# A change to a kernel

A Trainium2 kernel in Tile. Each change is traced through the code before it is run; then its result is given, and at the end why.

## The inputs

From the reference program:

~~~python
D_MODEL = 1024
BATCH = 1
SEQ = 1024
DEPTH = 2
N_MIXERS = 4
RMS_EPS = 1e-6
NEG = -1e30
D_FF = -(-(8 * D_MODEL) // (3 * 256)) * 256
HEAD_DIM = 64
ATT_HEADS = D_MODEL // HEAD_DIM
ROPE_DIM = HEAD_DIM // 4
ROPE_THETA = 500000.0
S5_GROUP = 16
S5_GROUPS = D_MODEL // S5_GROUP
S5_STATE = 64
S5_DT_MIN = 1e-3
S5_DT_MAX = 1e-1
DIL_PATTERNS = ((128, 1), (512, 4), (2048, 16))
DIL_BLOCK = 128
HGRN_HEAD_DIM = 128
HGRN_HEADS = D_MODEL // HGRN_HEAD_DIM
HGRN_CHUNK = 64
MOBA_BLOCK = 256
MOBA_TOPK = 3
MOBA_Q_CHUNK = 32
kernel_name = "hybrid_s5_dilated_hgrn2_moba_trunk"
~~~

The reference program's inputs, by name, type and shape:

~~~text
x: float32 [1, 1024, 1024]
positions: int32 [1, 1024]
norm_mix: float32 [2, 1024]
norm_ffn: float32 [2, 1024]
norm_final: float32 [1024]
s5_a_re: float32 [1, 64, 64]
s5_a_im: float32 [1, 64, 64]
s5_log_dt: float32 [1, 64]
s5_b_re: float32 [1, 64, 64, 16]
s5_b_im: float32 [1, 64, 64, 16]
s5_c_re: float32 [1, 64, 16, 64]
s5_c_im: float32 [1, 64, 16, 64]
s5_d: float32 [1, 1024]
s5_w_glu: float32 [1, 1024, 2048]
s5_b_glu: float32 [1, 2048]
dil_w_qkv: float32 [1, 1024, 3072]
dil_w_o: float32 [1, 1024, 1024]
hgrn_w_in: float32 [0, 1024, 4096]
hgrn_lower_bound: float32 [2, 1024]
hgrn_norm: float32 [0, 128]
hgrn_w_o: float32 [0, 1024, 1024]
moba_w_qkv: float32 [0, 1024, 3072]
moba_w_o: float32 [0, 1024, 1024]
ffn_w_gate_up: float32 [2, 1024, 5632]
ffn_w_down: float32 [2, 2816, 1024]
~~~

## The kernel

This version passes the check below. Parts that the changes do not touch are left out, as marked.

~~~python
import math
from contextlib import ExitStack
import numpy as np
import concourse.bass as bass
import concourse.tile as tile
from concourse import mybir
F32 = mybir.dt.float32
F32R = mybir.dt.float32r
I32 = mybir.dt.int32
AF = mybir.ActivationFunctionType
ALU = mybir.AluOpType
PSUM = bass.MemoryType.PSUM
DRAM = bass.MemoryType.DRAM
D = 1024
S = 1024
NT = 8
DFF = 2816
NF = DFF // 128
HEADS = 16
EPS = 1e-6
NEG = -1e30
MAGIC = 12582912.0
# ... lines 23 to 28 left out
PI_SAFE = 3.1415925
ROPE_THETA = 500000.0
def shape_constants():
    ident = np.eye(128, dtype=np.float32)
    i16 = np.tile(np.eye(16, dtype=np.float32), (8, 1))
    p = np.arange(128)[:, None]
    u = np.arange(1024)[None, :]
    delta = p + 896 - u
    c = ((delta >= 0) & (delta <= 128)).astype(np.float64)
# ... lines 38 to 40 left out
    inv = (np.float32(ROPE_THETA) ** (-np.arange(0, 16, 2, dtype=np.float32) / np.float32(16))).astype(np.float32)
    inv = np.broadcast_to(inv[None, :], (128, 8)).copy()
    return {"ident": ident, "i16": i16, "lc": lc, "inv": inv}
def trunk(tc, a, out, dbg=None):
    nc = tc.nc
    V, A, G, T = nc.vector, nc.scalar, nc.gpsimd, nc.tensor
    top = ExitStack()
    const = top.enter_context(tc.tile_pool(name="const", bufs=1))
    wpool = top.enter_context(tc.tile_pool(name="wpool", bufs=3))
    big = top.enter_context(tc.tile_pool(name="big", bufs=32))
    t2p = top.enter_context(tc.tile_pool(name="t2p", bufs=5))
    cnt = [0]
    def uid(s):
        cnt[0] += 1
        return f"{s}_{cnt[0]}"
    def B4(name, dt=F32, shape=(128, 1024)):
        return big.tile(list(shape), dt, tag="b4", name=uid(name))
    def T2(name, dt=F32, shape=(128, 512)):
        return t2p.tile(list(shape), dt, tag="t2", name=uid(name))
    def dump(name, ap):
        if dbg is not None and name in dbg:
            nc.sync.dma_start(dbg[name], ap)
    def copy(o, i):
        A.activation(o, i, AF.Copy)
    ident = const.tile([128, 128], F32, name="ident")
    nc.sync.dma_start(ident, a["ident"])
    vec = const.tile([128, 56], F32, name="vec")
    ones_c = const.tile([128, 1], F32, name="ones_c")
    V.memset(ones_c, 1.0 / D)
    mhalf = const.tile([128, 8], F32, name="mhalf")
    V.memset(mhalf, -0.5)
    halfpi = const.tile([128, 1], F32, name="halfpi")
    V.memset(halfpi, math.pi / 2)
    def load_w(src, g=None, view=(8, 128)):
        raw = wpool.tile([128, 1024], F32, tag="raw", name=uid("wraw"), bufs=2)
        hi = whl.tile([128, 1024], F32R, tag="whi", name=uid("whi"), bufs=3)
        lo = whl.tile([128, 1024], F32R, tag="wlo", name=uid("wlo"), bufs=3)
        for dst, s in src:
            nc.sync.dma_start(dst(raw), s)
        if g is not None:
            r3 = raw.rearrange("p (k c) -> p k c", k=view[0])
            G.tensor_tensor(r3, r3, g.unsqueeze(2).to_broadcast([128, view[0], view[1]]), op=ALU.mult)
        copy(hi, raw)
        V.tensor_sub(lo, raw, hi.bitcast(F32))
        return hi, lo
    def w_cols(w, c0):
        return [(lambda r: r.rearrange("p (k c) -> p k c", k=8),
                 w[:, c0:c0 + 128].rearrange("(k p) c -> p k c", p=128))]
    def w_rows(w, k):
        return [(lambda r: r, w[k * 128:(k + 1) * 128, :])]
    def mm3(ps, lh, ll, rh, rl, first, last):
        T.matmul(ps, lh, rh, start=first, stop=False)
        T.matmul(ps, lh, rl, start=False, stop=False)
        T.matmul(ps, ll, rh, start=False, stop=last)
    def sincos(pool, shape, theta, tag):
        n = pool.tile(shape, F32, name=tag + "_n")
        V.tensor_scalar(n, theta, 1.0 / (2 * math.pi), MAGIC, op0=ALU.mult, op1=ALU.add)
        V.tensor_scalar(n, n, MAGIC, None, op0=ALU.subtract)
# ... lines 99 to 102 left out
        co = pool.tile(shape, F32, name=tag + "_c")
        si = pool.tile(shape, F32, name=tag + "_s")
        A.activation(si, theta, AF.Sin)
        A.activation(co, n, AF.Sin, bias=halfpi, scale=-1.0)
        return co, si
    def exp_acc(pool, shape, x, tag):
        n = pool.tile(shape, F32, name=tag + "_n")
        r = pool.tile(shape, F32, name=tag + "_r")
        q = pool.tile(shape, F32, name=tag + "_q")
        e = pool.tile(shape, I32, name=tag + "_e")
        V.tensor_scalar(r, x, -87.0, 88.0, op0=ALU.max, op1=ALU.min)
        V.tensor_scalar(n, r, LOG2E, MAGIC, op0=ALU.mult, op1=ALU.add)
        V.tensor_scalar(n, n, MAGIC, None, op0=ALU.subtract)
        V.scalar_tensor_tensor(r, n, -LN2_HI, r, op0=ALU.mult, op1=ALU.add)
        V.scalar_tensor_tensor(r, n, -LN2_LO, r, op0=ALU.mult, op1=ALU.add)
        V.tensor_scalar(e, n, 127.0, 8388608.0, op0=ALU.add, op1=ALU.mult)
        V.tensor_scalar(q, r, 1.0 / 5040, None, op0=ALU.mult)
        for cst in (1.0 / 720, 1.0 / 120, 1.0 / 24, 1.0 / 6, 0.5, 1.0):
            V.scalar_tensor_tensor(q, q, cst, r, op0=ALU.add, op1=ALU.mult)
        o = pool.tile(shape, F32, name=tag + "_o")
        V.scalar_tensor_tensor(o, q, 1.0, e.bitcast(F32), op0=ALU.add, op1=ALU.mult)
        return o
    s5 = ExitStack()
    s5b = s5.enter_context(tc.tile_pool(name="s5b", bufs=6))
    def SB(name, dt=F32, shape=(128, 1024)):
        return s5b.tile(list(shape), dt, tag="s5b", name=uid(name))
    sm = s5.enter_context(tc.tile_pool(name="sm", bufs=1))
    kp = s5.enter_context(tc.tile_pool(name="kp", bufs=1))
    ptr = s5.enter_context(tc.tile_pool(name="ptr", bufs=4, space=PSUM))
    pey = s5.enter_context(tc.tile_pool(name="pey", bufs=2, space=PSUM))
    dram = s5.enter_context(tc.tile_pool(name="scr", bufs=1, space=DRAM))
    def PT(name):
        return ptr.tile([128, 512], F32, tag="ptr", name=uid(name))
    st = sm.tile([32, 2, 128], F32, name="st")
    ldt = sm.tile([32, 2], F32, name="ldt")
    ldx = sm.tile([32, 2, 64], F32, name="ldx")
    vst = sm.tile([56, 128], F32, name="vst")
# ... lines 140 to 147 left out
    i16 = sm.tile([128, 16], F32, name="i16")
    A.dma_start(i16, a["i16"])
    bt = B4("bt", shape=(128, 2, 32, 16))
    craw = B4("craw", shape=(128, 2, 4, 2, 64))
    gb = T2("gb", shape=(128, 32, 16))
    for ri, nm in ((0, "s5_b_re"), (1, "s5_b_im")):
        A.dma_start(bt[:, ri], a[nm][0].rearrange("(q e) p c -> (e p) q c", e=2))
    for e in range(2):
        gsrc = a["norm_mix"][0].rearrange("(q e c) -> e q c", e=2, c=16)[e]
        A.dma_start(gb[64 * e:64 * e + 64], gsrc.unsqueeze(0).to_broadcast([64, 32, 16]))
    for ri, nm in ((0, "s5_c_re"), (1, "s5_c_im")):
        for b in range(4):
            for e in range(2):
                cs = a[nm][0].rearrange("(b q e) c p -> b e q c p", b=4, e=2)[b, e]
                A.dma_start(craw[:, ri, b, e], cs)
    X = []
    ss = sm.tile([128, 8], F32, name="ss")
    xv = a["x"][0].rearrange("(m j) d -> j m d", j=8)
    for j in range(8):
        xj = B4(f"x{j}")
        nc.sync.dma_start(xj, xv[j])
        X.append(xj)
        junk = B4("junk")
        A.activation(junk, xj, AF.Square, accum_out=ss[:, j:j + 1])
    V.tensor_scalar(ss, ss, 1.0 / D, EPS, op0=ALU.mult, op1=ALU.add)
    rs0 = sm.tile([128, 8], F32, name="rs0")
    G.tensor_tensor(rs0, ss, mhalf, op=ALU.pow)
    V.tensor_copy(ldx, ldt.unsqueeze(2).to_broadcast([32, 2, 64]))
    pp = PT("pp")
    T.transpose(pp[:, 0:32], st[:, 0], ident[:32, :32])
    T.transpose(pp[:, 32:64], st[:, 1], ident[:32, :32])
    T.transpose(pp[:, 64:96], ldx.rearrange("q e p -> q (e p)"), ident[:32, :32])
    T.transpose(pp[:, 96:152], vst, ident[:56, :56])
    lam = sm.tile([128, 3, 32], F32, name="lam")
    V.tensor_copy(lam.rearrange("p a q -> p (a q)"), pp[:, 0:96])
    copy(vec, pp[:, 96:152])
    bglu, g_mix1, g_ffn, dsk, g_mix0 = vec[:, 0:16], vec[:, 16:24], (vec[:, 24:32], vec[:, 32:40]), vec[:, 40:48], vec[:, 48:56]
    dt_ = exp_acc(sm, [128, 32], lam[:, 2], "edt")
    xe = sm.tile([128, 2, 32], F32, name="xe")
    V.tensor_mul(xe[:, 0], lam[:, 0], dt_)
    V.tensor_scalar(xe[:, 1], xe[:, 0], 8.0, None, op0=ALU.mult)
    ang = sm.tile([128, 8, 32], F32, name="ang")
    V.tensor_mul(ang[:, 0], lam[:, 1], dt_)
    n0 = sm.tile([128, 32], F32, name="n0")
    V.tensor_scalar(n0, ang[:, 0], 1.0 / (2 * math.pi), MAGIC, op0=ALU.mult, op1=ALU.add)
    V.tensor_scalar(n0, n0, MAGIC, None, op0=ALU.subtract)
# ... lines 194 to 198 left out
    mag = exp_acc(sm, [128, 2, 32], xe, "emag")
    pw = sm.tile([128, 2, 9, 32], F32, name="pw")
# ... lines 201 to 204 left out
    fr = sm.tile([128, 2, 32], F32, name="fr")
    ft = sm.tile([128, 3, 32], F32, name="ft")
# ... lines 207 to 218 left out
    bb = B4("bb", shape=(128, 2, 32, 16))
    btm = B4("btm", shape=(128, 2, 32, 16))
    V.tensor_mul(bt, bt, gb.unsqueeze(1).to_broadcast([128, 2, 32, 16]))
    def bc16(ap):
        return ap.unsqueeze(2).to_broadcast([128, 32, 16])
# ... lines 224 to 229 left out
    pt = sm.tile([128, 2, 4, 32], F32, name="pt")
# ... lines 231 to 234 left out
        dst = pw[:, :, lo_ + 1:lo_ + 1 + n]
# ... lines 236 to 241 left out
    pwr = sm.tile([128, 2, 8, 32], F32, name="pwr")
    for j in range(8):
        G.tensor_copy(pwr[:, :, j], pw[:, :, 8 - j])
    ct = B4("ct", shape=(128, 2, 32, 16))
    for ri in range(2):
# ... lines 247 to 250 left out
    tabs = [[B4(f"tab{ri}{h}", shape=(128, 16, 64)) for h in range(2)] for ri in range(2)]
    seam = sm.tile([128, 2, 2, 32], F32, name="seam")
    for h in range(2):
        tcs, tsn = tabs[0][h], tabs[1][h]
        qs = slice(16 * h, 16 * h + 16)
# ... lines 256 to 259 left out
        for k in range(1, 6):
# ... lines 261 to 268 left out
            V.tensor_mul(t2[:, :, :n], tcs[:, :, 0:n], wi)
            G.tensor_sub(tcs[:, :, n:2 * n], tcs[:, :, n:2 * n], t1[:, :, :n])
            G.tensor_add(tsn[:, :, n:2 * n], tsn[:, :, n:2 * n], t2[:, :, :n])
    V.tensor_mul(seam[:, 0, 0], mag[:, 1], wc[:, 7])
    V.tensor_copy(seam[:, 0, 1], seam[:, 0, 0])
    V.tensor_mul(seam[:, 1, 1], mag[:, 1], ws[:, 7])
    V.tensor_scalar(seam[:, 1, 0], seam[:, 1, 1], -1.0, None, op0=ALU.mult)
    dg = sm.tile([128, 8], F32, name="dg")
    V.tensor_mul(dg, dsk, g_mix0)
    rho = [sm.tile([128, 2, 4, 64], F32, name=f"rho{i}") for i in range(2)]
    bbd = [sm.tile([128, 2, 4, 32], F32, name=f"bbd{i}") for i in range(2)]
    kbuf = [sm.tile([128, 256], F32, name=f"kbuf{i}") for i in range(2)]
    sst = [sm.tile([128, 2, 4, 129], F32, name=f"sst{i}") for i in range(2)]
    for i in range(2):
        G.memset(rho[i], 0.0)
        G.memset(bbd[i], 0.0)
        G.memset(kbuf[i], 0.0)
        G.memset(sst[i], 0.0)
    scr = dram.tile([8, 128, 256], F32, name="scr")
    xts = top.enter_context(tc.tile_pool(name="xts", bufs=1, space=DRAM)).tile([8, 128, 1024], F32, name="xts")
    ZH, ZL = [], []
    for t in range(NT):
        qs = slice(4 * t, 4 * t + 4)
        pb = t % 2
        xt = B4(f"xT{t}")
        for hf in range(2):
            p = PT("pxT")
            for jj in range(4):
                T.transpose(p[:, jj * 128:(jj + 1) * 128], X[4 * hf + jj][:, 128 * t:128 * t + 128], ident)
            copy(xt[:, 512 * hf:512 * hf + 512], p)
        nc.sync.dma_start(xts[t], xt)
        u = SB("u", shape=(128, 8, 8, 16))
        for j in range(8):
            A.activation(u[:, :, j], X[j][:, 128 * t:128 * t + 128].rearrange("m (g c) -> m g c", c=16),
                         AF.Copy, scale=rs0[:, j:j + 1])
        U = SB("U", shape=(128, 8, 128))
        for hf in range(2):
            p = PT("pU")
            for gg in range(4):
                T.transpose(p[:, gg * 128:(gg + 1) * 128], u[:, 4 * hf + gg].rearrange("m j c -> m (j c)"), ident)
            copy(U[:, 4 * hf:4 * hf + 4].rearrange("p g m -> p (g m)"), p)
        def apw(tab, ri):
            return tab[:, ri, 0:8, qs].rearrange("p d q -> p q d").unsqueeze(3).to_broadcast([128, 4, 8, 16])
        def abc(tab, ri):
            return tab[:, ri, qs].unsqueeze(2).to_broadcast([128, 4, 8, 16])
        def cprod(dst, tab, mat, nm):
            m2 = SB(nm + "m", shape=(128, 2, 4, 8, 16))
            V.tensor_mul(dst[:, 0], apw(tab, 0), abc(mat, 0))
            V.tensor_mul(m2[:, 0], apw(tab, 1), abc(mat, 1))
            V.tensor_mul(dst[:, 1], apw(tab, 0), abc(mat, 1))
            V.tensor_mul(m2[:, 1], apw(tab, 1), abc(mat, 0))
            G.tensor_sub(dst[:, 0], dst[:, 0], m2[:, 0])
            G.tensor_add(dst[:, 1], dst[:, 1], m2[:, 1])
        P = SB("P", shape=(128, 2, 4, 8, 16))
        cprod(P, pwr, bb, "P")
        P0 = SB("P0", shape=(128, 2, 4, 128))
        for ri in range(2):
            p = PT("pP")
            for q in range(4):
                T.transpose(p[:, q * 128:(q + 1) * 128], P[:, ri, q].rearrange("p j c -> p (j c)"), ident)
            copy(P0[:, ri].rearrange("p q x -> p (q x)"), p)
        E = pey.tile([128, 2, 4, 128], F32, tag="ey", name=uid("E"))
        for ri in range(2):
            for q in range(4):
                for e in range(2):
                    T.matmul(E[64 * e:64 * e + 64, ri, q], P0[:, ri, q, 64 * e:64 * e + 64], U[:, 2 * q + e],
                             start=True, stop=True)
        tcs = tabs[0][t // 4][:, 4 * (t % 4):4 * (t % 4) + 4].unsqueeze(2).to_broadcast([128, 4, 2, 64])
        tsn = tabs[1][t // 4][:, 4 * (t % 4):4 * (t % 4) + 4].unsqueeze(2).to_broadcast([128, 4, 2, 64])
        R = B4("R", shape=(128, 2, 2, 4, 64))
        R2 = B4("R2", shape=(128, 2, 2, 4, 64))
        def ev(ri):
            return E[:, ri].rearrange("p q (s m) -> p q s m", s=2)
        def rv(tl, ri):
            return tl[:, :, ri].rearrange("p s q m -> p q s m")
        V.tensor_mul(rv(R, 0), ev(0), tcs)
        V.tensor_mul(rv(R2, 0), ev(1), tsn)
        V.tensor_mul(rv(R, 1), ev(1), tcs)
        V.tensor_mul(rv(R2, 1), ev(0), tsn)
        G.tensor_add(R[:, :, 0], R[:, :, 0], R2[:, :, 0])
        G.tensor_sub(R[:, :, 1], R[:, :, 1], R2[:, :, 1])
        copy(rho[pb][:, :, :, 1:64],
             mag[:, 1, qs].unsqueeze(1).unsqueeze(3).to_broadcast([128, 2, 4, 63]))
        W = B4("W", shape=(128, 2, 2, 4, 64))
        rflat = rho[pb].rearrange("p r q m -> p (r q m)")
        V.tensor_tensor_scan(W[:, 0].rearrange("p r q m -> p (r q m)"), rflat,
                             R[:, 0].rearrange("p r q m -> p (r q m)"), 0.0, ALU.mult, ALU.add)
        sx = kp.tile([128, 2, 2, 4, 1], F32, tag="sx", name=uid("sx"), bufs=2)
        V.tensor_mul(sx[:, 0], W[:, 0, :, :, 63:64], seam[:, 0, :, qs].unsqueeze(3))
        for ri in range(2):
            V.tensor_mul(sx[:, 1, ri], W[:, 0, 1 - ri, :, 63:64], seam[:, 1, ri, qs].unsqueeze(2))
        V.tensor_add(sx[:, 0], sx[:, 0], sx[:, 1])
        V.tensor_add(R[:, 1, :, :, 0:1], R[:, 1, :, :, 0:1], sx[:, 0])
        V.tensor_tensor_scan(W[:, 1].rearrange("p r q m -> p (r q m)"), rflat,
                             R[:, 1].rearrange("p r q m -> p (r q m)"), 0.0, ALU.mult, ALU.add)
        sd = sst[pb]
        R3 = B4("R3", shape=(128, 2, 4, 2, 64))
        def wv(ri):
            return W[:, :, ri].rearrange("p s q m -> p q s m")
        def sv(ri):
            return sd[:, ri, :, 1:129].rearrange("p q (s m) -> p q s m", s=2)
        V.tensor_mul(sv(0), wv(0), tcs)
        V.tensor_mul(R3[:, 0], wv(1), tsn)
        V.tensor_mul(sv(1), wv(1), tcs)
        V.tensor_mul(R3[:, 1], wv(0), tsn)
        G.tensor_sub(sd[:, 0, :, 1:129], sd[:, 0, :, 1:129], R3[:, 0].rearrange("p q s m -> p q (s m)"))
        G.tensor_add(sd[:, 1, :, 1:129], sd[:, 1, :, 1:129], R3[:, 1].rearrange("p q s m -> p q (s m)"))
        GG = B4("GG", shape=(128, 2, 4, 8, 16))
        m2 = B4("Gm", shape=(128, 2, 4, 8, 16))
        nct = kp.tile([128, 4, 16], F32, tag="nct", name=uid("nct"), bufs=2)
        V.tensor_scalar(nct, ct[:, 1, qs], -1.0, None, op0=ALU.mult)
        ncb = nct.unsqueeze(2).to_broadcast([128, 4, 8, 16])
        V.tensor_mul(GG[:, 0], apw(pw, 0), abc(ct, 0))
        V.tensor_mul(m2[:, 0], apw(pw, 1), abc(ct, 1))
        V.tensor_mul(GG[:, 1], apw(pw, 0), ncb)
        V.tensor_mul(m2[:, 1], apw(pw, 1), abc(ct, 0))
        G.tensor_sub(GG, GG, m2)
        for e in range(2):
            copy(bbd[pb][64 * e:64 * e + 64, :, :, 16 * e:16 * e + 16], bb[64 * e:64 * e + 64, :, qs])
        pk = PT("pk")
        for q in range(4):
            for ri in range(2):
                T.matmul(pk[32 * q:32 * q + 32, 0:128], bbd[pb][:, ri, q], GG[:, ri, q].rearrange("p d c -> p (d c)"),
                         start=(ri == 0), stop=(ri == 1))
        copy(kbuf[pb][:, 128:256], pk[:, 0:128])
        V.scalar_tensor_tensor(kbuf[pb][:, 128:144], i16, dg[:, t:t + 1], kbuf[pb][:, 128:144], op0=ALU.mult, op1=ALU.add)
        nc.sync.dma_start(scr[t], kbuf[pb])
        T0 = B4("T0", shape=(128, 8, 128))
        sview = scr[t].rearrange("(g c) w -> c g w", c=16)
        for j in range(8):
            nc.sync.dma_start(T0[16 * j:16 * j + 16], sview[:, :, 128 - 16 * j:256 - 16 * j])
        Y = pey.tile([128, 2, 4, 128], F32, tag="ey", name=uid("Y"))
        for e in range(2):
            for q in range(4):
                T.matmul(Y[:, e, q], U[:, 2 * q + e], T0[:, 2 * q + e], start=True, stop=False)
                for ri in range(2):
                    T.matmul(Y[:, e, q], sd[64 * e:64 * e + 64, ri, q, 0:128],
                             GG[64 * e:64 * e + 64, ri, q].rearrange("p d c -> p (d c)"),
                             start=False, stop=(ri == 1))
        Z = B4("Z", shape=(128, 8, 4, 2, 16))
        for e in range(2):
            A.activation(Z[:, :, :, e].rearrange("m i q c -> m q i c"),
                         Y[:, e].rearrange("m q (i c) -> m q i c", c=16), AF.Gelu_apprx_tanh)
        zh, zl = B4(f"zh{t}", F32R), B4(f"zl{t}", F32R)
        for hf in range(2):
            p = PT("pZ")
            for ii in range(4):
                T.transpose(p[:, ii * 128:(ii + 1) * 128], Z[:, 4 * hf + ii].rearrange("m q e c -> m (q e c)"), ident)
            cs = slice(512 * hf, 512 * hf + 512)
            copy(zh[:, cs], p)
            V.tensor_sub(zl[:, cs], p, zh[:, cs].bitcast(F32))
        ZH.append(zh)
        ZL.append(zl)
        dump(f"z{t}", zh.bitcast(F32))
        dump(f"zl{t}", zl.bitcast(F32))
    s5.close()
    whl = top.enter_context(tc.tile_pool(name="whl", bufs=3))
    hlp = top.enter_context(tc.tile_pool(name="hlp", bufs=8))
    rpool = top.enter_context(tc.tile_pool(name="rpool", bufs=1))
    ff = ExitStack()
    pm = ff.enter_context(tc.tile_pool(name="pm", bufs=8, space=PSUM))
    def PB(name):
        return pm.tile([128, 512], F32, tag="b", name=uid(name))
    def half(ap, hf):
        return ap[:, 512 * hf:512 * hf + 512]
    HH, HL = [], []
    acc = B4("acc0")
    accv = acc.rearrange("p (m i) -> p i m", i=8)
    for m in range(NT):
        wv_ = load_w(w_cols(a["s5_w_glu"][0], 128 * m))
        wg_ = load_w(w_cols(a["s5_w_glu"][0], 1024 + 128 * m))
        ps = [[PB("glu") for _ in range(2)] for _ in range(2)]
        for k in range(NT):
            ks = slice(128 * k, 128 * k + 128)
            for hf in range(2):
                for vg, w in ((0, wv_), (1, wg_)):
                    mm3(ps[hf][vg], w[0][:, ks], w[1][:, ks], half(ZH[k], hf), half(ZL[k], hf), k == 0, k == NT - 1)
        hh = B4(f"hh{m}", F32R)
        hl = hlp.tile([128, 1024], F32R, tag="hl", name=uid("hl"))
        xt = B4("xtl")
        nc.sync.dma_start(xt, xts[m])
        for hf in range(2):
            sg = T2("sg")
            A.activation(sg, ps[hf][1], AF.Sigmoid, bias=bglu[:, 8 + m:9 + m])
            V.scalar_tensor_tensor(sg, ps[hf][0], bglu[:, m:m + 1], sg, op0=ALU.add, op1=ALU.mult)
            V.tensor_add(sg, sg, half(xt, hf))
            sg3 = sg.rearrange("p (i m) -> p i m", i=4)
            hs = slice(4 * hf, 4 * hf + 4)
            hv = hh.rearrange("p (m i) -> p i m", i=8)[:, hs]
            lv = hl.rearrange("p (m i) -> p i m", i=8)[:, hs]
            copy(hv, sg3)
            V.tensor_sub(lv, sg3, hv.bitcast(F32))
            if m == 0:
                A.activation(accv[:, hs], sg3, AF.Square)
            else:
                A.activation(sg, sg, AF.Square)
                G.tensor_add(accv[:, hs], accv[:, hs], sg3)
# ... lines 466 to 468 left out
    def rstd_compact(acc, nm):
        p = PB("st")
        for b in range(8):
            T.matmul(p[:, b:b + 1], acc[:, 128 * b:128 * b + 128], ones_c, start=True, stop=True)
        ms = rpool.tile([128, 8], F32, name=nm + "_ms")
        V.tensor_scalar(ms, p[:, 0:8], EPS, None, op0=ALU.add)
        r = rpool.tile([128, 8], F32, name=nm + "_r")
        G.tensor_tensor(r, ms, mhalf, op=ALU.pow)
        return r
    def rstd_bcast(acc, nm):
        r = rstd_compact(acc, nm)
        rb = B4(nm + "rb")
        for hf in range(2):
            p = PB("rb")
            for b in range(4):
                c = 4 * hf + b
                T.matmul(p[:, 128 * b:128 * b + 128], r[:, c:c + 1].to_broadcast([128, 128]), ident, start=True, stop=True)
            copy(half(rb, hf), p)
        return rb
    def gate_up(layer, acc):
        w = a["ffn_w_gate_up"][layer]
        g = g_ffn[layer]
        hid = []
        rb = None
        for m in range(NF):
            wg_ = load_w(w_cols(w, 128 * m), g)
            wu_ = load_w(w_cols(w, DFF + 128 * m), g)
            ps = [[PB("gu") for _ in range(2)] for _ in range(2)]
            for k in range(NT):
                ks = slice(128 * k, 128 * k + 128)
                for hf in range(2):
                    for vg, ww in ((0, wg_), (1, wu_)):
                        mm3(ps[hf][vg], ww[0][:, ks], ww[1][:, ks], half(HH[k], hf), half(HL[k], hf), k == 0, k == NT - 1)
            if rb is None:
                rb = rstd_bcast(acc, f"ffn{layer}")
            hd = B4(f"hid{layer}_{m}")
            for hf in range(2):
                s_ = T2("s_")
                V.tensor_mul(s_, ps[hf][0], half(rb, hf))
                V.tensor_mul(half(hd, hf), ps[hf][1], half(rb, hf))
                A.activation(s_, s_, AF.Silu)
                G.tensor_mul(half(hd, hf), half(hd, hf), s_)
            hid.append(hd)
        return hid
    def split_half(src, hf):
        h_, l_ = T2("sh", F32R), T2("sl", F32R)
        copy(h_, half(src, hf))
        V.tensor_sub(l_, half(src, hf), h_.bitcast(F32))
        return h_, l_
    def down_feature(src, w, acc, tag):
        nk = len(src)
        for hf in range(2):
            ps = [PB("dn") for _ in range(8)]
            for k0 in range(0, nk, 2):
                ws_ = [load_w(w_rows(w, k)) for k in (k0, k0 + 1)]
                ss_ = [split_half(src[k], hf) for k in (k0, k0 + 1)]
                for m in range(NT):
# ... lines 526 to 542 left out
    hid = gate_up(0, acc)
# ... lines 544 to 547 left out
    at = ExitStack()
    am = at.enter_context(tc.tile_pool(name="am", bufs=1))
    pqk = at.enter_context(tc.tile_pool(name="pqk", bufs=1, space=PSUM))
    psc = at.enter_context(tc.tile_pool(name="psc", bufs=2, space=PSUM))
    ptp = at.enter_context(tc.tile_pool(name="ptp", bufs=2, space=PSUM))
    pov = at.enter_context(tc.tile_pool(name="pov", bufs=1, space=PSUM))
    lc = B4("lc")
    nc.sync.dma_start(lc, a["lc"])
    posi = am.tile([128, 8], I32, name="posi")
    nc.sync.dma_start(posi, a["positions"][0].rearrange("(t p) -> p t", p=128))
    inv = am.tile([128, 8], F32, name="inv")
    nc.sync.dma_start(inv, a["inv"])
    posf = am.tile([128, 8], F32, name="posf")
    V.tensor_copy(posf, posi)
    th = am.tile([128, 8, 8], F32, name="th")
# ... lines 563 to 565 left out
    O = [None] * 8
    def w_qk(p, kq):
        ks = slice(512 * kq, 512 * kq + 512)
        r = []
        for x in range(2):
            c0 = 1024 * x + 128 * p
            r.append((lambda rw, x=x: rw.rearrange("p (k x c) -> p k x c", k=4, x=2)[:, :, x],
                      wqkv[ks, c0:c0 + 128].rearrange("(k p) c -> p k c", p=128)))
        return r
    def w_v(p, kq):
        ks = slice(512 * kq, 512 * kq + 512)
        c0 = 2048 + 128 * p
        return [(lambda rw: rw.rearrange("p (k c) -> p k c", k=4),
                 wqkv[ks, c0:c0 + 256].rearrange("(k p) c -> p k c", p=128))]
    vt = {}
    qkst = {}
    def proj256(ws_, tau):
        p = pqk.tile([128, 512], F32, tag="qk", name=uid("pqk"))
        ts_ = slice(128 * tau, 128 * tau + 128)
        for k in range(NT):
            w = ws_[k // 4]
            cs = slice(256 * (k % 4), 256 * (k % 4) + 256)
            mm3(p[:, 0:256], HH[k][:, ts_], HL[k][:, ts_], w[0][:, cs], w[1][:, cs], k == 0, k == NT - 1)
        return p
    def stage_v(p):
        ws_ = [load_w(w_v(p, kq), g_mix1[:, 4 * kq:4 * kq + 4], (4, 256)) for kq in range(2)]
        tl = [B4(f"v{p}_{i}", F32R, (128, 8, 2, 64)) for i in range(4)]
        for tau in range(8):
            ps = proj256(ws_, tau)
            for i in range(4):
                src = ps[:, 64 * i:64 * i + 64]
                A.activation(tl[i][:, tau, 0], src, AF.Copy, scale=rs1[:, tau:tau + 1])
                V.scalar_tensor_tensor(tl[i][:, tau, 1], src, rs1[:, tau:tau + 1], tl[i][:, tau, 0].bitcast(F32),
                                       op0=ALU.mult, op1=ALU.subtract)
        for i in range(4):
            vt[2 * p + i] = tl[i]
    def stage_qk(p):
        ws_ = [load_w(w_qk(p, kq), g_mix1[:, 4 * kq:4 * kq + 4], (4, 256)) for kq in range(2)]
        nat = [B4(f"nat{p}{i}", shape=(128, 4, 4, 64)) for i in range(2)]
        for tau in range(8):
# ... lines 606 to 608 left out
        for hf in range(2):
            tl = nat[hf]
            rp = T2("rp", shape=(128, 4, 4, 4, 8))
            cb = rc[:, 4 * hf:4 * hf + 4].unsqueeze(2).to_broadcast([128, 4, 4, 8])
            sb = rsn[:, 4 * hf:4 * hf + 4].unsqueeze(2).to_broadcast([128, 4, 4, 8])
            x1, x2 = tl[:, :, :, 0:8], tl[:, :, :, 8:16]
            G.tensor_mul(rp[:, 0], x1, cb)
            G.tensor_mul(rp[:, 1], x2, sb)
# ... lines 617 to 619 left out
            G.tensor_add(x2, rp[:, 2], rp[:, 3])
        Q = [B4(f"Q{p}{h}", F32R) for h in range(2)]
        KH = [B4(f"KH{p}{h}", F32R) for h in range(2)]
        KL = B4(f"KL{p}", F32R)
        for hf in range(2):
            cs = slice(512 * hf, 512 * hf + 512)
            for x in range(2):
                pt_ = ptp.tile([128, 512], F32, tag="pt", name=uid("ptqk"))
# ... lines 628 to 630 left out
                for h in range(2):
                    own = slice(64 * h, 64 * h + 64)
                    oth = slice(64 - 64 * h, 128 - 64 * h)
                    if x == 0:
                        copy(Q[h][own, cs], pt_[own])
                        V.tensor_sub(Q[h][oth, cs], pt_[own], Q[h][own, cs].bitcast(F32))
                    else:
                        copy(KH[h][own, cs], pt_[own])
                        copy(KH[h][oth, cs], pt_[own])
                if x == 1:
                    for h in range(2):
                        own = slice(64 * h, 64 * h + 64)
                        V.tensor_sub(KL[own, cs], pt_[own], KH[h][own, cs].bitcast(F32))
        qkst[p] = (Q, KH, KL)
    def stage_attn(p):
        Q, KH, KL = qkst.pop(p)
        o = B4(f"o{p}")
        O[p] = o
        for h in range(2):
            own = slice(64 * h, 64 * h + 64)
            v = vt.pop(2 * p + h)
            den = am.tile([128, 8], F32, tag="den", name=uid("den"), bufs=2)
            pos = [None] * 8
            for gq in range(4):
                for i in (2 * gq, 2 * gq + 1):
                    n = 128 * (i + 1)
                    qs = slice(128 * i, 128 * i + 128)
                    sc = psc.tile([128, 1024], F32, tag="sc", name=uid("sc"))
                    for c0 in range(0, n, 512):
                        w = min(512, n - c0)
                        T.matmul(sc[:, c0:c0 + w], Q[h][:, qs], KH[h][:, c0:c0 + w], start=True, stop=False)
                        T.matmul(sc[:, c0:c0 + w], Q[h][own, qs], KL[own, c0:c0 + w], start=False, stop=True)
                    s_ = B4("s_")
                    mx = am.tile([128, 2], F32, tag="mx", name=uid("mx"), bufs=4)
                    V.tensor_tensor_reduce(s_[:, 0:n], sc[:, 0:n], lc[:, 896 - 128 * i:1024], op0=ALU.add, op1=ALU.max,
                                           scale=1.0, scalar=-3.0e38, accum_out=mx[:, 0:1])
                    V.tensor_scalar(mx[:, 1:2], mx[:, 0:1], -0.125, None, op0=ALU.mult)
                    A.activation(s_[:, 0:n], s_[:, 0:n], AF.Exp, bias=mx[:, 1:2], scale=0.125, accum_out=den[:, i:i + 1])
                    pos[i] = s_
                po = pov.tile([128, 256], F32, tag="po", name=uid("po"))
                nj = 2 * gq + 2
                for jp in range(gq + 1):
                    pt_ = ptp.tile([128, 2, 2, 128], F32, tag="pt", name=uid("ptp"))
# ... lines 674 to 703 left out
                rd = am.tile([128, 2], F32, tag="rd", name=uid("rd"), bufs=2)
                V.reciprocal(rd, den[:, 2 * gq:2 * gq + 2])
                pr = ptp.tile([128, 512], F32, tag="pt", name=uid("prd"))
                for ii in range(2):
                    T.matmul(pr[:, 128 * ii:128 * ii + 128], rd[:, ii:ii + 1].to_broadcast([128, 128]), ident, start=True, stop=True)
                rdb = am.tile([64, 256], F32, tag="rdb", name=uid("rdb"), bufs=1)
                copy(rdb, pr[0:64, 0:256])
                ol = am.tile([64, 256], F32, tag="ol", name=uid("ol"), bufs=1)
# ... lines 712 to 722 left out
    pm = ff.enter_context(tc.tile_pool(name="pm2", bufs=8, space=PSUM))
    acc = B4("acc2")
    down_feature(O, a["dil_w_o"][0], acc, "h2")
    hid = gate_up(1, acc)
    gf = B4("gf")
    nc.sync.dma_start(gf, a["norm_final"].unsqueeze(0).to_broadcast([128, 1024]))
    identr = const.tile([128, 128], F32R, name="identr")
    copy(identr, ident)
    wd = a["ffn_w_down"][1]
    for hf in range(2):
# ... lines 733 to 742 left out
        for tt in range(4):
# ... lines 744 to 748 left out
            fs = rpool.tile([128, 4], F32, tag="fs", name=uid("fs"), bufs=2)
# ... lines 750 to 761 left out
_INS = ["x", "positions", "norm_mix", "norm_ffn", "norm_final", "s5_a_re", "s5_a_im", "s5_log_dt", "s5_b_re",
        "s5_b_im", "s5_c_re", "s5_c_im", "s5_d", "s5_w_glu", "s5_b_glu", "dil_w_qkv", "dil_w_o", "ffn_w_gate_up",
        "ffn_w_down"]
def kernel(**inputs):
# ... lines 766 to 771 left out
    for name, arr in data.items():
        arrays[f"in_{name}_dram"] = arr
        aps[name] = nc.dram_tensor(f"in_{name}_dram", arr.shape, mybir.dt.from_np(arr.dtype), kind="ExternalInput").ap()
    out = nc.dram_tensor("out_0_dram", (1, S, D), F32, kind="ExternalOutput").ap()
# ... lines 776 to 780 left out
~~~

## The check

Each version is built for the chip and then run in the instruction-level simulator with its race detector on. The run must end, and the outputs must be finite and agree with the reference within bounds. A version can fail by a data race, a semaphore race, a deadlock, NaN or inf, wrong values, a read of memory that it has not written, or a refusal by the build. The simulator fills memory that was never written with NaN and refuses most reads of bytes that still belong to an earlier tile. Tile gives a tile its slot at its first write; tiles of one tag take their slots in the order in which the code first writes them, while other ready work may be reordered; a deadlock over slots is found when the kernel is built.

## Change 1, to the kernel above

~~~diff
--- before.py
+++ after.py
@@ -47,14 +47,17 @@
     top = ExitStack()
     const = top.enter_context(tc.tile_pool(name="const", bufs=1))
     wpool = top.enter_context(tc.tile_pool(name="wpool", bufs=3))
-    big = top.enter_context(tc.tile_pool(name="big", bufs=32))
+    zpool = top.enter_context(tc.tile_pool(name="zpool", bufs=16))
     t2p = top.enter_context(tc.tile_pool(name="t2p", bufs=5))
     cnt = [0]
     def uid(s):
         cnt[0] += 1
         return f"{s}_{cnt[0]}"
+    cur = {}
     def B4(name, dt=F32, shape=(128, 1024)):
-        return big.tile(list(shape), dt, tag="b4", name=uid(name))
+        return cur["big"].tile(list(shape), dt, tag="b4", name=uid(name))
+    def Z4(name, dt=F32, shape=(128, 1024)):
+        return zpool.tile(list(shape), dt, tag="z4", name=uid(name))
     def T2(name, dt=F32, shape=(128, 512)):
         return t2p.tile(list(shape), dt, tag="t2", name=uid(name))
     def dump(name, ap):
@@ -123,9 +126,7 @@
         V.scalar_tensor_tensor(o, q, 1.0, e.bitcast(F32), op0=ALU.add, op1=ALU.mult)
         return o
     s5 = ExitStack()
-    s5b = s5.enter_context(tc.tile_pool(name="s5b", bufs=6))
-    def SB(name, dt=F32, shape=(128, 1024)):
-        return s5b.tile(list(shape), dt, tag="s5b", name=uid(name))
+    cur["big"] = s5.enter_context(tc.tile_pool(name="big5", bufs=23))
     sm = s5.enter_context(tc.tile_pool(name="sm", bufs=1))
     kp = s5.enter_context(tc.tile_pool(name="kp", bufs=1))
     ptr = s5.enter_context(tc.tile_pool(name="ptr", bufs=4, space=PSUM))
@@ -164,7 +165,7 @@
     ss = sm.tile([128, 8], F32, name="ss")
     xv = a["x"][0].rearrange("(m j) d -> j m d", j=8)
     for j in range(8):
-        xj = B4(f"x{j}")
+        xj = Z4(f"x{j}")
         nc.sync.dma_start(xj, xv[j])
         X.append(xj)
         junk = B4("junk")
@@ -287,9 +288,14 @@
     scr = dram.tile([8, 128, 256], F32, name="scr")
     xts = top.enter_context(tc.tile_pool(name="xts", bufs=1, space=DRAM)).tile([8, 128, 1024], F32, name="xts")
     ZH, ZL = [], []
-    for t in range(NT):
-        qs = slice(4 * t, 4 * t + 4)
-        pb = t % 2
+    def apw(tab, ri, qs):
+        return tab[:, ri, 0:8, qs].rearrange("p d q -> p q d").unsqueeze(3).to_broadcast([128, 4, 8, 16])
+    def abc(tab, ri, qs):
+        return tab[:, ri, qs].unsqueeze(2).to_broadcast([128, 4, 8, 16])
+    def tabq(ri, t):
+        return tabs[ri][t // 4][:, 4 * (t % 4):4 * (t % 4) + 4].unsqueeze(2).to_broadcast([128, 4, 2, 64])
+    us, Us, Ps, Gs, Ts, Es = {}, {}, {}, {}, {}, {}
+    def st_x(t):
         xt = B4(f"xT{t}")
         for hf in range(2):
             p = PT("pxT")
@@ -297,44 +303,83 @@
                 T.transpose(p[:, jj * 128:(jj + 1) * 128], X[4 * hf + jj][:, 128 * t:128 * t + 128], ident)
             copy(xt[:, 512 * hf:512 * hf + 512], p)
         nc.sync.dma_start(xts[t], xt)
-        u = SB("u", shape=(128, 8, 8, 16))
+    def st_u(t):
+        u = B4("u", shape=(128, 8, 8, 16))
         for j in range(8):
             A.activation(u[:, :, j], X[j][:, 128 * t:128 * t + 128].rearrange("m (g c) -> m g c", c=16),
                          AF.Copy, scale=rs0[:, j:j + 1])
-        U = SB("U", shape=(128, 8, 128))
+        U = B4("U", shape=(128, 8, 128))
         for hf in range(2):
             p = PT("pU")
             for gg in range(4):
                 T.transpose(p[:, gg * 128:(gg + 1) * 128], u[:, 4 * hf + gg].rearrange("m j c -> m (j c)"), ident)
             copy(U[:, 4 * hf:4 * hf + 4].rearrange("p g m -> p (g m)"), p)
-        def apw(tab, ri):
-            return tab[:, ri, 0:8, qs].rearrange("p d q -> p q d").unsqueeze(3).to_broadcast([128, 4, 8, 16])
-        def abc(tab, ri):
-            return tab[:, ri, qs].unsqueeze(2).to_broadcast([128, 4, 8, 16])
-        def cprod(dst, tab, mat, nm):
-            m2 = SB(nm + "m", shape=(128, 2, 4, 8, 16))
-            V.tensor_mul(dst[:, 0], apw(tab, 0), abc(mat, 0))
-            V.tensor_mul(m2[:, 0], apw(tab, 1), abc(mat, 1))
-            V.tensor_mul(dst[:, 1], apw(tab, 0), abc(mat, 1))
-            V.tensor_mul(m2[:, 1], apw(tab, 1), abc(mat, 0))
-            G.tensor_sub(dst[:, 0], dst[:, 0], m2[:, 0])
-            G.tensor_add(dst[:, 1], dst[:, 1], m2[:, 1])
-        P = SB("P", shape=(128, 2, 4, 8, 16))
-        cprod(P, pwr, bb, "P")
-        P0 = SB("P0", shape=(128, 2, 4, 128))
+        Us[t] = U
+    def st_p(t):
+        qs = slice(4 * t, 4 * t + 4)
+        P = B4("P", shape=(128, 2, 4, 8, 16))
+        m2 = B4("Pm", shape=(128, 2, 4, 8, 16))
+        V.tensor_mul(P[:, 0], apw(pwr, 0, qs), abc(bb, 0, qs))
+        V.tensor_mul(m2[:, 0], apw(pwr, 1, qs), abc(bb, 1, qs))
+        V.tensor_mul(P[:, 1], apw(pwr, 0, qs), abc(bb, 1, qs))
+        G.tensor_mul(m2[:, 1], apw(pwr, 1, qs), abc(bb, 0, qs))
+        G.tensor_sub(P[:, 0], P[:, 0], m2[:, 0])
+        G.tensor_add(P[:, 1], P[:, 1], m2[:, 1])
+        Ps[t] = P
+    def st_pt(t):
+        P = Ps[t]
+        P0 = B4("P0", shape=(128, 2, 4, 128))
         for ri in range(2):
             p = PT("pP")
             for q in range(4):
                 T.transpose(p[:, q * 128:(q + 1) * 128], P[:, ri, q].rearrange("p j c -> p (j c)"), ident)
             copy(P0[:, ri].rearrange("p q x -> p (q x)"), p)
+        Ps[t] = P0
+    def st_g(t):
+        qs = slice(4 * t, 4 * t + 4)
+        GG = B4("GG", shape=(128, 2, 4, 8, 16))
+        m2 = B4("Gm", shape=(128, 2, 4, 8, 16))
+        nct = kp.tile([128, 4, 16], F32, tag="nct", name=uid("nct"), bufs=2)
+        V.tensor_scalar(nct, ct[:, 1, qs], -1.0, None, op0=ALU.mult)
+        ncb = nct.unsqueeze(2).to_broadcast([128, 4, 8, 16])
+        V.tensor_mul(GG[:, 0], apw(pw, 0, qs), abc(ct, 0, qs))
+        V.tensor_mul(m2[:, 0], apw(pw, 1, qs), abc(ct, 1, qs))
+        V.tensor_mul(GG[:, 1], apw(pw, 0, qs), ncb)
+        V.tensor_mul(m2[:, 1], apw(pw, 1, qs), abc(ct, 0, qs))
+        G.tensor_sub(GG, GG, m2)
+        Gs[t] = GG
+    def st_k(t):
+        qs = slice(4 * t, 4 * t + 4)
+        pb = t % 2
+        GG = Gs[t]
+        for e in range(2):
+            copy(bbd[pb][64 * e:64 * e + 64, :, :, 16 * e:16 * e + 16], bb[64 * e:64 * e + 64, :, qs])
+        pk = PT("pk")
+        for q in range(4):
+            for ri in range(2):
+                T.matmul(pk[32 * q:32 * q + 32, 0:128], bbd[pb][:, ri, q], GG[:, ri, q].rearrange("p d c -> p (d c)"),
+                         start=(ri == 0), stop=(ri == 1))
+        copy(kbuf[pb][:, 128:256], pk[:, 0:128])
+        V.scalar_tensor_tensor(kbuf[pb][:, 128:144], i16, dg[:, t:t + 1], kbuf[pb][:, 128:144], op0=ALU.mult, op1=ALU.add)
+        nc.sync.dma_start(scr[t], kbuf[pb])
+        T0 = B4("T0", shape=(128, 8, 128))
+        sview = scr[t].rearrange("(g c) w -> c g w", c=16)
+        for j in range(8):
+            nc.sync.dma_start(T0[16 * j:16 * j + 16], sview[:, :, 128 - 16 * j:256 - 16 * j])
+        Ts[t] = T0
+    def st_e(t):
+        qs = slice(4 * t, 4 * t + 4)
+        pb = t % 2
+        P0, U = Ps.pop(t), Us[t]
+        copy(rho[pb][:, :, :, 1:64],
+             mag[:, 1, qs].unsqueeze(1).unsqueeze(3).to_broadcast([128, 2, 4, 63]))
         E = pey.tile([128, 2, 4, 128], F32, tag="ey", name=uid("E"))
         for ri in range(2):
             for q in range(4):
                 for e in range(2):
                     T.matmul(E[64 * e:64 * e + 64, ri, q], P0[:, ri, q, 64 * e:64 * e + 64], U[:, 2 * q + e],
                              start=True, stop=True)
-        tcs = tabs[0][t // 4][:, 4 * (t % 4):4 * (t % 4) + 4].unsqueeze(2).to_broadcast([128, 4, 2, 64])
-        tsn = tabs[1][t // 4][:, 4 * (t % 4):4 * (t % 4) + 4].unsqueeze(2).to_broadcast([128, 4, 2, 64])
+        tcs, tsn = tabq(0, t), tabq(1, t)
         R = B4("R", shape=(128, 2, 2, 4, 64))
         R2 = B4("R2", shape=(128, 2, 2, 4, 64))
         def ev(ri):
@@ -347,8 +392,12 @@
         V.tensor_mul(rv(R2, 1), ev(0), tsn)
         G.tensor_add(R[:, :, 0], R[:, :, 0], R2[:, :, 0])
         G.tensor_sub(R[:, :, 1], R[:, :, 1], R2[:, :, 1])
-        copy(rho[pb][:, :, :, 1:64],
-             mag[:, 1, qs].unsqueeze(1).unsqueeze(3).to_broadcast([128, 2, 4, 63]))
+        Es[t] = R
+    def st_s(t):
+        qs = slice(4 * t, 4 * t + 4)
+        pb = t % 2
+        R = Es.pop(t)
+        tcs, tsn = tabq(0, t), tabq(1, t)
         W = B4("W", shape=(128, 2, 2, 4, 64))
         rflat = rho[pb].rearrange("p r q m -> p (r q m)")
         V.tensor_tensor_scan(W[:, 0].rearrange("p r q m -> p (r q m)"), rflat,
@@ -373,30 +422,8 @@
         V.tensor_mul(R3[:, 1], wv(0), tsn)
         G.tensor_sub(sd[:, 0, :, 1:129], sd[:, 0, :, 1:129], R3[:, 0].rearrange("p q s m -> p q (s m)"))
         G.tensor_add(sd[:, 1, :, 1:129], sd[:, 1, :, 1:129], R3[:, 1].rearrange("p q s m -> p q (s m)"))
-        GG = B4("GG", shape=(128, 2, 4, 8, 16))
-        m2 = B4("Gm", shape=(128, 2, 4, 8, 16))
-        nct = kp.tile([128, 4, 16], F32, tag="nct", name=uid("nct"), bufs=2)
-        V.tensor_scalar(nct, ct[:, 1, qs], -1.0, None, op0=ALU.mult)
-        ncb = nct.unsqueeze(2).to_broadcast([128, 4, 8, 16])
-        V.tensor_mul(GG[:, 0], apw(pw, 0), abc(ct, 0))
-        V.tensor_mul(m2[:, 0], apw(pw, 1), abc(ct, 1))
-        V.tensor_mul(GG[:, 1], apw(pw, 0), ncb)
-        V.tensor_mul(m2[:, 1], apw(pw, 1), abc(ct, 0))
-        G.tensor_sub(GG, GG, m2)
-        for e in range(2):
-            copy(bbd[pb][64 * e:64 * e + 64, :, :, 16 * e:16 * e + 16], bb[64 * e:64 * e + 64, :, qs])
-        pk = PT("pk")
-        for q in range(4):
-            for ri in range(2):
-                T.matmul(pk[32 * q:32 * q + 32, 0:128], bbd[pb][:, ri, q], GG[:, ri, q].rearrange("p d c -> p (d c)"),
-                         start=(ri == 0), stop=(ri == 1))
-        copy(kbuf[pb][:, 128:256], pk[:, 0:128])
-        V.scalar_tensor_tensor(kbuf[pb][:, 128:144], i16, dg[:, t:t + 1], kbuf[pb][:, 128:144], op0=ALU.mult, op1=ALU.add)
-        nc.sync.dma_start(scr[t], kbuf[pb])
-        T0 = B4("T0", shape=(128, 8, 128))
-        sview = scr[t].rearrange("(g c) w -> c g w", c=16)
-        for j in range(8):
-            nc.sync.dma_start(T0[16 * j:16 * j + 16], sview[:, :, 128 - 16 * j:256 - 16 * j])
+    def st_y(t):
+        sd, U, T0, GG = sst[t % 2], Us.pop(t), Ts.pop(t), Gs.pop(t)
         Y = pey.tile([128, 2, 4, 128], F32, tag="ey", name=uid("Y"))
         for e in range(2):
             for q in range(4):
@@ -409,7 +436,10 @@
         for e in range(2):
             A.activation(Z[:, :, :, e].rearrange("m i q c -> m q i c"),
                          Y[:, e].rearrange("m q (i c) -> m q i c", c=16), AF.Gelu_apprx_tanh)
-        zh, zl = B4(f"zh{t}", F32R), B4(f"zl{t}", F32R)
+        Es[t] = Z
+    def st_z(t):
+        Z = Es.pop(t)
+        zh, zl = Z4(f"zh{t}", F32R), Z4(f"zl{t}", F32R)
         for hf in range(2):
             p = PT("pZ")
             for ii in range(4):
@@ -421,8 +451,35 @@
         ZL.append(zl)
         dump(f"z{t}", zh.bitcast(F32))
         dump(f"zl{t}", zl.bitcast(F32))
+    st_p(0)
+    st_u(0)
+    st_pt(0)
+    st_g(0)
+    st_k(0)
+    st_u(1)
+    for t in range(NT + 1):
+        if t < NT:
+            st_e(t)
+        if t + 1 < NT:
+            st_p(t + 1)
+        if t + 2 < NT:
+            st_u(t + 2)
+        if t < NT:
+            st_s(t)
+        if t + 1 < NT:
+            st_pt(t + 1)
+            st_g(t + 1)
+            st_k(t + 1)
+        if t < NT:
+            if t < 4:
+                st_x(2 * t)
+                st_x(2 * t + 1)
+            st_y(t)
+        if t > 0:
+            st_z(t - 1)
     s5.close()
     whl = top.enter_context(tc.tile_pool(name="whl", bufs=3))
+    cur["big"] = top.enter_context(tc.tile_pool(name="big", bufs=16))
     hlp = top.enter_context(tc.tile_pool(name="hlp", bufs=8))
     rpool = top.enter_context(tc.tile_pool(name="rpool", bufs=1))
     ff = ExitStack()
@@ -435,13 +492,12 @@
     acc = B4("acc0")
     accv = acc.rearrange("p (m i) -> p i m", i=8)
     for m in range(NT):
-        wv_ = load_w(w_cols(a["s5_w_glu"][0], 128 * m))
-        wg_ = load_w(w_cols(a["s5_w_glu"][0], 1024 + 128 * m))
         ps = [[PB("glu") for _ in range(2)] for _ in range(2)]
-        for k in range(NT):
-            ks = slice(128 * k, 128 * k + 128)
+        for vg in range(2):
+            w = load_w(w_cols(a["s5_w_glu"][0], 1024 * vg + 128 * m))
             for hf in range(2):
-                for vg, w in ((0, wv_), (1, wg_)):
+                for k in range(NT):
+                    ks = slice(128 * k, 128 * k + 128)
                     mm3(ps[hf][vg], w[0][:, ks], w[1][:, ks], half(ZH[k], hf), half(ZL[k], hf), k == 0, k == NT - 1)
         hh = B4(f"hh{m}", F32R)
         hl = hlp.tile([128, 1024], F32R, tag="hl", name=uid("hl"))
@@ -491,17 +547,16 @@
         hid = []
         rb = None
         for m in range(NF):
-            wg_ = load_w(w_cols(w, 128 * m), g)
-            wu_ = load_w(w_cols(w, DFF + 128 * m), g)
             ps = [[PB("gu") for _ in range(2)] for _ in range(2)]
-            for k in range(NT):
-                ks = slice(128 * k, 128 * k + 128)
+            for vg in range(2):
+                ww = load_w(w_cols(w, DFF * vg + 128 * m), g)
                 for hf in range(2):
-                    for vg, ww in ((0, wg_), (1, wu_)):
+                    for k in range(NT):
+                        ks = slice(128 * k, 128 * k + 128)
                         mm3(ps[hf][vg], ww[0][:, ks], ww[1][:, ks], half(HH[k], hf), half(HL[k], hf), k == 0, k == NT - 1)
             if rb is None:
                 rb = rstd_bcast(acc, f"ffn{layer}")
-            hd = B4(f"hid{layer}_{m}")
+            hd = Z4(f"hid{layer}_{m}") if m < 16 else B4(f"hid{layer}_{m}")
             for hf in range(2):
                 s_ = T2("s_")
                 V.tensor_mul(s_, ps[hf][0], half(rb, hf))
@@ -589,7 +644,7 @@
         return p
     def stage_v(p):
         ws_ = [load_w(w_v(p, kq), g_mix1[:, 4 * kq:4 * kq + 4], (4, 256)) for kq in range(2)]
-        tl = [B4(f"v{p}_{i}", F32R, (128, 8, 2, 64)) for i in range(4)]
+        tl = [Z4(f"v{p}_{i}", F32R, (128, 8, 2, 64)) for i in range(4)]
         for tau in range(8):
             ps = proj256(ws_, tau)
             for i in range(4):
@@ -620,7 +675,7 @@
             G.tensor_add(x2, rp[:, 2], rp[:, 3])
         Q = [B4(f"Q{p}{h}", F32R) for h in range(2)]
         KH = [B4(f"KH{p}{h}", F32R) for h in range(2)]
-        KL = B4(f"KL{p}", F32R)
+        KL = Z4(f"KL{p}", F32R)
         for hf in range(2):
             cs = slice(512 * hf, 512 * hf + 512)
             for x in range(2):
@@ -644,7 +699,7 @@
         qkst[p] = (Q, KH, KL)
     def stage_attn(p):
         Q, KH, KL = qkst.pop(p)
-        o = B4(f"o{p}")
+        o = Z4(f"o{p}")
         O[p] = o
         for h in range(2):
             own = slice(64 * h, 64 * h + 64)
~~~

### Trace

1. The diff, in order.
   - `big` (32 slots) goes; `zpool` (16, tag `z4`) arrives. `B4` now reads `cur["big"]`.
   - `s5b` (6 slots) goes; `big5` (23) serves the S5 phase.
   - X tiles move to `Z4`.
   - The `t` loop splits into `st_x, st_u, st_p, st_pt, st_g, st_k, st_e, st_s, st_y, st_z`, run as a software pipeline. One product moves to `G.tensor_mul`.
   - After `s5.close()`, `big` reopens with 16 slots.
   - The glu and gate/up loops put `vg` outermost.
   - hid 0 to 15, v, KL and o move to `Z4`.

2. Space in the S5 phase. zpool 65536 + big5 94208 + t2p 10240 + raw 8192 = 178176 bytes per partition. const: 512+224+512 plus three small tiles at 32 each = 1344. Printed `sm` tiles: st 1024, ldt 32, ldx 512, vst 512, i16 64, ss and rs0 64, lam 384, edt 640, xe 256, ang 1024, n0 128, sincos of eight rows 3072, emag 1280, pw 2304, fr 256, ft 384, pt 1024, pwr 2048, seam 512, dg 32, rho 4096, bbd 2048, kbuf 2048, sst 8256: 32000. kp: nct 512, sx 128. Sum 212160. The Trainium skill's SBUF page gives about 208 KiB usable. It fits by about 700 bytes on the printed lines. An unseen `sm` tile could break it, but none is shown. Growth over the passing version is 4096 bytes.

3. Space later. 16+16 slots equal the old 32; `whl`, `hlp` and `rpool` keep their sizes. No growth.

4. Do the Z slots free in time? X takes 8, and zh/zl 0 to 3 take the other 8. `zh4` is first written in trip 5's `st_z(4)` and needs an X slot. X readers: `st_u(7)` is in trip 5, before `st_z(4)`; `st_x(6)` and `st_x(7)` are in trip 3. Every X reader precedes it, so no cycle. After trip 8, exactly 16 z tiles are live.

5. Does `big5` hold? Persistent: bb, ct, four tabs = 6. Near `st_y(t)`: U(t), U(t+1), U(t+2), GG two, T0 two, P0(t+1), Z(t-1), Z(t): 10 more, giving 16 of 23. The temporaries u, P, Pm, Gm, R, R2, W, R3 and xT have their last readers in or before the stages just run, with at most a few open at once. Before the loop, X no longer occupies B4, leaving 23 against the old 24 remaining slots; the printed tiles there are mostly short-lived.

6. Are dictionary entries overwritten early? `Es[t]` is R at `st_e(t)`, popped by `st_s(t)`, then Z from `st_y(t)`, popped in trip t+1. At trip 0, `Es[0]` goes R, Z; trip 1 adds `Es[1]` and pops `Es[0]` last. `Ps[0]` goes from P to P0 in `st_pt(0)` before `st_e(0)` pops it; `st_pt(t+1)` precedes `st_e(t+1)`. `Us[t]`: u(0) and u(1) are made before the loop, u(2) in trip 0, u(7) in trip 5; popped by `st_y`. All present.

7. Double-buffered statics. Trip t: `st_s(t)` writes `sst[t%2]`, and `st_y(t)` reads it before `st_s(t+2)`. `st_k(t+1)` writes bbd and kbuf of the other parity than t; their readers from t-1 come earlier in program order. `rho[pb]` is filled in `st_e(t)`, read by both scans in `st_s(t)`, and refilled in trip t+2. Tracked RAW/WAR edges cover each. Column 0 of rho and sst still comes from the memsets.

8. PSUM: `pey` order is E0, Y0, E1, Y1, with two slots. E is consumed in `st_e`, Y in `st_y`; neither waits on a later tile. `ptr` tiles are copied out within their stage, except none held across stages.

9. `G.tensor_mul(m2[:, 1], apw(pwr,1), abc(bb,0))`: all SBUF fp32, start partition 0, same 4x8x16 shape. GpSimd may not touch PSUM; it does not here. `G.tensor_sub` reads `m2[:, 0]` from Vector through a tracked edge.

10. Is `st_x` complete before `xtl` reads? Trips 0 to 3 write xts 0 to 7; `nc.sync.dma_start(xt, xts[m])` follows, tracked.

11. Glu reorder. For m: four banks; `w` for vg=0 runs hf 0 and 1, k 0 to 7, then vg=1. Each `ps[hf][vg]` sees start at k=0 and stop at k=7 in its own bank, so no `first_mm` clears another group. In `gate_up`, `ww` is the tile and `w` stays the DRAM weight. `DFF * vg + 128 * m` yields the old columns. Weight tiles fall from two pairs live to one.

12. Slots in FFN. Z: hid 0 to 15 reuse the ZH/ZL slots after glu's last m. B4: HH 8 + acc + rb + hid 16 to 21 = 16, and acc's last printed reader is `rstd_bcast` after m=0. It fits. For down, B4 has HH 8 + hid 6 + the `acc` passed to `down_feature` = 15, one spare; old was 31 of 32, also one spare. `down_feature` is partly left out, but the slack is equal. Final phase: HH 8 + 6 + gf = 15, one spare as in the old 31.

13. Attention slots. Z: o up to 8, v 4 to 6, KL 1 or 2: at most about 14 of 16. B4: HH 8 + lc + nat 2 + Q 2 + KH 2 = 15 in `stage_qk`; in `stage_attn` HH 8 + lc + Q, KH 4 + two `s_` = 15. Would it fit if `stage_qk(p+1)` ran ahead of `stage_attn(p)`? Then 8+1+4+4+2 = 19 exceeds 16 and slots would cycle. The order of calls is in the left-out lines 712 to 722; `qkst` permits either order, so nothing printed establishes that failure.

14. Weighing. No race or missing write appears: pipeline stages use tracked tiles, and Z reuse is closed by `st_u(7)` and `st_x(7)` preceding `st_z(4)`. The riskiest new access is `zh4` over X's slot, closed by that order. The residual risks are a B4 slot deadlock in attention if Q/K is staged ahead, then the SBUF margin of about 700 bytes. Neither is shown, so the forecast is that the check passes.

Verdict before the run: it passes the check (chance of passing: 66 in 100).

### Result

The version passed the check.

## Why change 1 passed

A near version deadlocked:

~~~text
DeadlockException: Deadlock detected!
Tile wraw_302_1987 (needed by I-1990, InstDMACopy from kernel.py::82) is waiting for a slot of tag 'raw' of pool 'wpool' (bufs=2); all of that tag's slots are held by wraw_287_1857, wraw_290_1911.
Tile zh4_234_1546 (needed by I-1553, InstActivation from kernel.py::67) is waiting for a slot of tag 'z4' of pool 'zpool' (bufs=16); all of that tag's slots are held by x0_4_131, x1_6_135, x2_8_139, x3_10_143, x4_12_147, x5_14_151, x6_16_155, x7_18_159, zh0_118_846, zh1_147_1021, zh2_176_1196, zh3_205_1371, zl0_119_847, zl1_148_1022, zl2_177_1197, zl3_206_1372.
[cut]
~~~

From that version to this one:

~~~diff
--- before.py
+++ after.py
@@ -472,5 +472,7 @@
             st_k(t + 1)
         if t < NT:
-            st_x(t)
+            if t < 4:
+                st_x(2 * t)
+                st_x(2 * t + 1)
             st_y(t)
         if t > 0:
~~~

The place nearest to breaking is `zpool`, with 16 slots. The eight `X` tiles and zh/zl for t = 0 to 3 fill all of them, so `zh4` needs an `X` slot. `st_z(4)` runs in trip 5, so the last readers of some `X` tile must not depend on work behind that point.

`st_u(7)` is called in trip 5 ahead of `st_z(4)`. The lines `st_x(2 * t)` and `st_x(2 * t + 1)` under `if t < 4:` finish `st_x(7)` in trip 3. Each `st_x` reads all eight `X` tiles, so after `st_u(7)` every one of them can be released.

The near version called `st_x(t)`, which put `st_x(6)` and `st_x(7)` in trips 6 and 7, after the first write of `zh4`. Its message shows `zh4_234_1546` waiting on tag `z4`, with the holders being x0 to x7, zh0 to zh3 and zl0 to zl3. The blocked path from `zh4` back to `st_x(6)` and `st_x(7)` is not printed (`[cut]`). The wait on `raw` likely follows from the same block. In the glu loads, which pass no `g`, the readers of a `raw` tile are `copy(hi, raw)` and `V.tensor_sub(lo, raw, hi.bitcast(F32))`, and they write tiles of `whl`, a pool opened only after `s5.close()`, behind the blocked S5 stages. That link is inferred, since its path is not printed either.

The deciding rule comes from the stated slot rule and the message: a tile takes its slot at its first write, and the last readers of some holder must not depend on work behind that write.

On a chip. No chip run of this version is shown, and a pass in the simulator leaves that open.

The trace in hindsight. The forecast was right. Step 4 decided it: `st_x(6)` and `st_x(7)` fall in trip 3 and `st_u(7)` in trip 5, all before `st_z(4)`, and the near version's message confirms the 16 holders it counted. The build settles the two open doubts: the margin of step 2, about 700 bytes, left enough space, and the order of attention calls, left out and so not guessed in step 13, does not run out of B4 slots. Step 12 rested partly on the left-out body of `down_feature`, which the build also cleared of a slot deadlock.

To carry over. When long-lived input tiles and later outputs share one tag in a software pipeline, list the trip of each input's last reader and check that it precedes the first write of the output that needs the freed slot.
